# A change to a kernel

A Trainium2 kernel in raw Bass. Each change is traced through the code before it is run; then its result is given, and at the end why.

## The inputs

From the reference program:

~~~python
D_MODEL = 1024
BATCH = 1
SEQ = 1024
DEPTH = 1
DEC_BATCH = 8
DEC_SEQ = 1
PAST_LEN = 4096
PAGE_SIZE = 128
MLA_HEADS = 8
Q_LORA = 384
KV_LORA = 256
QK_NOPE = 64
QK_ROPE = 32
V_HEAD = 64
Q_BLOCK = 128
RET_HEADS = 4
RET_DK = 128
RET_DV = 256
RET_CHUNK = 128
PEER_HEADS = 8
N_KEYS = 128
N_EXPERTS = N_KEYS * N_KEYS
PEER_DQ = 256
PEER_TOPK = 16
PEER_BLOCK = 128
ROPE_BASE = 10000.0
EPS = 1e-6
IN_WIDTH = Q_LORA + KV_LORA + QK_ROPE + 2 * RET_HEADS * RET_DK + 2 * RET_HEADS * RET_DV + 2 * D_MODEL
kernel_name = 'hybrid_mla_retention_peer_step'
_drawn_inputs = setup_inputs
def setup_inputs(seed: int = 0) -> dict:
    key = jax.random.key(seed)
    ks = jax.random.split(key, 24)
    f32 = jnp.float32
    n_pages = PAST_LEN // PAGE_SIZE
    n_phys = (DEC_BATCH * n_pages * 5) // 4
    def nrm(k, shape, scale):
        return jax.random.normal(k, shape, f32) * scale
    def gain(k, shape):
        return 1.0 + 0.02 * jax.random.normal(k, shape, f32)
    page_table = jax.random.permutation(ks[5], n_phys)[: DEC_BATCH * n_pages].reshape(DEC_BATCH, n_pages).astype(jnp.int32)
    return {
        'x_prompt': nrm(ks[0], (BATCH, SEQ, D_MODEL), 1.0),
        'x_sample': nrm(ks[1], (DEC_BATCH, DEC_SEQ, D_MODEL), 1.0),
        'cache_ckv': nrm(ks[2], (DEPTH, n_phys, PAGE_SIZE, KV_LORA), 1.0),
        'cache_krope': nrm(ks[3], (DEPTH, n_phys, PAGE_SIZE, QK_ROPE), 1.0),
        'state_ret': nrm(ks[4], (DEPTH, DEC_BATCH, RET_HEADS, RET_DK, RET_DV), RET_DK ** -0.5),
        'page_table': page_table,
        'attn_norm_g': gain(ks[6], (DEPTH, D_MODEL)),
        'w_in': nrm(ks[7], (DEPTH, D_MODEL, IN_WIDTH), D_MODEL ** -0.5),
        'q_norm_g': gain(ks[8], (DEPTH, Q_LORA)),
        'w_uq': nrm(ks[9], (DEPTH, Q_LORA, MLA_HEADS * (QK_NOPE + QK_ROPE)), Q_LORA ** -0.5),
        'kv_norm_g': gain(ks[10], (DEPTH, KV_LORA)),
        'w_uk': nrm(ks[11], (DEPTH, KV_LORA, MLA_HEADS, QK_NOPE), KV_LORA ** -0.5),
        'w_uv': nrm(ks[12], (DEPTH, KV_LORA, MLA_HEADS, V_HEAD), KV_LORA ** -0.5),
        'ret_norm_g': gain(ks[13], (DEPTH, RET_HEADS * RET_DV)),
        'w_oa': nrm(ks[14], (DEPTH, MLA_HEADS * V_HEAD, D_MODEL), (MLA_HEADS * V_HEAD) ** -0.5),
        'w_ob': nrm(ks[15], (DEPTH, RET_HEADS * RET_DV, D_MODEL), (RET_HEADS * RET_DV) ** -0.5),
        'w_out': nrm(ks[16], (DEPTH, D_MODEL, D_MODEL), D_MODEL ** -0.5),
        'ffn_norm_g': gain(ks[17], (DEPTH, D_MODEL)),
        'peer_w_q': nrm(ks[18], (DEPTH, D_MODEL, PEER_HEADS * PEER_DQ), D_MODEL ** -0.5),
        'peer_sub_keys': nrm(ks[19], (DEPTH, 2, PEER_HEADS, N_KEYS, PEER_DQ // 2), (PEER_DQ // 2) ** -0.5),
        'peer_u': nrm(ks[20], (DEPTH, N_EXPERTS, D_MODEL), D_MODEL ** -0.5),
        'peer_v': nrm(ks[21], (DEPTH, N_EXPERTS, D_MODEL), PEER_HEADS ** -0.5),
        'final_norm_g': gain(ks[22], (D_MODEL,)),
    }
def setup_inputs(seed=0):
    import zlib
    import numpy as np
    out = dict(_drawn_inputs(seed))
    spreads = {}
    factors = {'cache_krope': 2.79,
     'q_norm_g': 8.0,
     'kv_norm_g': 2.738,
     'ret_norm_g': 10.425,
     'final_norm_g': 7.679,
     'ffn_norm_g': 4.343}
    for name, (base, spread) in spreads.items():
        noise = np.random.default_rng([zlib.crc32(name.encode()), seed]).standard_normal(out[name].shape)
        drawn = base * np.exp(spread * noise) if base else spread * noise
        out[name] = __import__('jax').numpy.asarray(drawn.astype(out[name].dtype))
    for name, factor in factors.items():
        out[name] = (out[name] * factor).astype(out[name].dtype)
    return out
~~~

## The kernel

This version passes the check below. Parts that the changes do not touch are left out, as marked.

~~~python
from contextlib import ExitStack
import numpy as np
import concourse.bass as bass
from concourse import mybir
ALU = mybir.AluOpType
ACT = mybir.ActivationFunctionType
F32 = mybir.dt.float32
I32 = mybir.dt.int32
U32 = mybir.dt.uint32
AX = mybir.AxisListType.X
ds = bass.ds
P = 128
EPS = 1e-6
ROPE_BASE = 10000.0
TOPK = 16
NEG = -1e30
# ... lines 17 to 21 left out
        self.sem, self.per = sem, per
    def wait(self, eng, t, k=None):
        value = t * self.per + (self.per if k is None else k)
        if isinstance(value, int) and value <= 0:
            return
        eng.wait_ge(self.sem, value)
class Link:
    def __init__(self, sem):
        self.sem, self.k = sem, 0
# ... lines 31 to 34 left out
    def mark(self, ins):
        ins.then_inc(self.sem, 1)
        self.k += 1
    def join(self, eng):
        eng.wait_ge(self.sem, self.k)
class Jobs:
    def __init__(self, filled, drained, order, banks, blocks, before=None):
        self.filled, self.drained, self.banks, self.before, self.blocks = filled, drained, banks, before, blocks
# ... lines 43 to 47 left out
    def bank(self, t, name, i=0):
        return self.banks[(self.at[t, name] + i) % len(self.banks)]
    def may_fill(self, pe, t, name, i=0):
        j = self.at[t, name] + i
        if self.before is not None and j < len(self.banks):
            pe.wait_ge(self.before.drained, self.before.total)
        if j >= len(self.banks):
            pe.wait_ge(self.drained, j + 1 - len(self.banks))
    def wait_filled(self, eng, t, name, i=0):
        assert name not in self.blocks
        eng.wait_ge(self.filled, self.fills[t, name] + i + 1)
    def wait_drained(self, eng, t, name, i=0):
        if t >= 0:
            eng.wait_ge(self.drained, self.at[t, name] + i + 1)
def program(nc, a, out, const):
    _, SEQ, D = a["x_prompt"].shape
    NB = a["x_sample"].shape[0]
    _, NPHYS, PAGE, KVL = a["cache_ckv"].shape
    ROPE = a["cache_krope"].shape[3]
    _, _, RH, RDK, RDV = a["state_ret"].shape
    NPAGES = a["page_table"].shape[1]
    QL = a["q_norm_g"].shape[1]
    NH = a["w_uk"].shape[2]
    NOPE = a["w_uk"].shape[3]
    VH = a["w_uv"].shape[3]
    _, _, PH, NK, PD = a["peer_sub_keys"].shape
    assert PAGE == P and NK == P and PD == P and RDK == P and D == 1024 and NB == 8
    HD = NOPE + ROPE
    T = SEQ // P
    KC = D // P
    QC = QL // P
    SCALE = float(HD) ** -0.5
# ... lines 80 to 104 left out
    for t, part in order:
# ... lines 106 to 111 left out
    with ExitStack() as ctx:
        def sb(name, words, dt=F32):
            return ctx.enter_context(nc.sbuf_tensor(name, [P, words], dt))
        def sem(name):
            return ctx.enter_context(nc.semaphore(name))
        def signal(name, per=1):
            return Signal(sem(name), per)
        def grid(ap, n):
            return ap.rearrange("p (a b) -> p a b", a=n)
        ident = sb("ident", P)
# ... lines 122 to 127 left out
        decay_t = sb("decay_t", RH * P)
        q_decay = sb("q_decay", RH * P)
# ... lines 130 to 138 left out
        KV = sb("KV", max(NH * SEQ, NPAGES * KVL) + max(T * NH * VH, NPAGES * ROPE + 3072))
        VAT = max(NH * SEQ, NPAGES * KVL)
# ... lines 141 to 155 left out
        WK = sb("WK", max(4 * D, NPAGES * P) + 8)
        sc = [WK[:, 0:D], WK[:, 3 * D:4 * D]]
        pt = WK[:, D:2 * D]
        maskb = WK[:, 2 * D:3 * D]
        xn2 = maskb
        xload = WK[:, 3 * D:4 * D]
        oa = WK[:, 3 * D:4 * D]
        rqk = WK[:, 3 * D:4 * D]
        rqt, rqd, rkt, kd = (WK[:, i * 512:(i + 1) * 512] for i in range(4))
        at = WK[:, 3 * D:3 * D + 512]
        wide = sb("wide", 2 * D)
        t2, oret = wide[:, 0:D], wide[:, D:2 * D]
        qb = sb("qb", NH * HD)
# ... lines 169 to 172 left out
        stat = sb("stat", 16)
        nr = sb("nr", 48)
        mx, nmx, sums = sb("mx", NH), sb("nmx", NH), sb("sums", NH)
# ... lines 176 to 185 left out
        i0, i1 = sb("i0", P), sb("i1", P)
        gs = sb("gs", 2 * PH)
        cuts = [0]
        def cut(words):
            cuts.append(cuts[-1] + words)
# ... lines 191 to 208 stand in the diff
        p_sel = decay_t[:, 2 * P:2 * P + NB + TOPK]
        p_tmp = decay_t[:, 3 * P:4 * P]
        p_idf, p_wt, p_dots, p_ga, p_gb, p_coef = (q_decay[:, i * PH:(i + 1) * PH] for i in range(6))
        p_selc = q_decay[:, P:P + PH * NB]
        p_id = pe_id[T % 2][:, 0:PH]
        p_x = t2
        p_u = [rows[:, i * D:(i + 1) * D] for i in range(4)] + [WK[:, i * D:(i + 1) * D] for i in range(4)]
        p_v = [KV[:, i * D:(i + 1) * D] for i in range(7)] + [xt[:, :]]
        PS = ctx.enter_context(nc.psum_tensor("PS", [P, 8 * 512], F32))
        bank = [PS[:, i * 512:(i + 1) * 512] for i in range(8)]
# ... lines 219 to 237 left out
        A = Jobs(sem("act_filled"), sem("act_drained"), a_order, bank[0:3], blocks)
        DJ = Jobs(sem("dve_filled"), sem("dve_drained"),
                 [(t, n, c) for t in range(T) for n, c in (("retA", 1), ("stateU", 1), ("score", NH), ("out", 2), ("pscore", 2))],
                 [PS[:, 4 * 512:6 * 512]], blocks)
        KJ = Jobs(sem("keys_filled"), sem("keys_drained"), [(0, "keys", 4)], bank[0:4], blocks)
        s_names = [("xT", 2), ("linA", NA), ("qlT", 1), ("ckT", 1), ("rqT", 1), ("uq", NU), ("qnT", 1), ("qrT", 1),
                   ("ukT", 4), ("qabs", 1), ("rg", 2), ("bT", 2), ("ob", 2), ("ovT", 1), ("oa", 2), ("gate", 4),
                   ("mT", 2), ("x2T", 2), ("wq", 4), ("pqT", 4)]
        AS = Jobs(sem("s_act_filled"), sem("s_act_drained"), [(0, n, c) for n, c in s_names], bank[0:2], blocks, A)
        DS = Jobs(sem("s_dve_filled"), sem("s_dve_drained"), [(0, "out", 2), (0, "pscore", 2)], [PS[:, 4 * 512:6 * 512]],
# ... lines 248 to 280 left out
        NPAIR = PH * TOPK
        on_pe = []
        for n in range(T * NPAIR):
            turn = (n + LAG) % NPAIR // 2
            busy = n + LAG < (T - 1) * NPAIR and any(a <= turn < b for a, b in VECTOR_TURNS)
# ... lines 286 to 293 left out
        turn_of = {turn: i for i, turn in enumerate(turns)}
# ... lines 295 to 320 left out
        s_state_new = signal("s_state_new")
        s_state_stored = [sem(f"s_state_stored{i}") for i in range(3)]
        s_masked = signal("s_masked", 2)
        s_outer = signal("s_outer")
        s_oret = signal("s_oret")
        s_zero = sem("s_zero")
# ... lines 327 to 338 stand in the diff
        s_rowm = signal("s_rowm")
        s_diff = signal("s_diff")
# ... lines 341 to 348 stand in the diff
        s_pv_new = signal("s_pv_new")
        s_osc = signal("s_osc")
        s_ot_filled = signal("s_ot_filled")
        s_ota = signal("s_ota")
        s_ov_filled = sem("s_ov_filled")
# ... lines 354 to 408 left out
                sp_blocks(sp, t + 1, "linA")
        def sp_store_y(sp, t, n=P):
            y_ready.wait(sp, t)
            dst = (out["y_p"][0][ds(t * P, P), :] if n == P else out["y_s"].rearrange("b s d -> (b s) d"))
            sp.dma_start(dst, xr[t % 2][0:n, :]).then_inc(y_stored, 16)
# ... lines 414 to 419 stand in the diff
        def s_state_buf(b):
            at_ = VAT + NPAGES * ROPE + b % 3 * RH * RDV
            return KV[:, at_:at_ + RH * RDV]
        def sp_sample(sp):
# ... lines 424 to 427 left out
            def load_pages(g):
                _, numbers = nc.values_load_multi_w_load_instructions(
                    pages_reg[0:1, 4 * g:4 * g + 4], engines=[mybir.EngineType.SP], min_val=0, max_val=NPHYS - 1)
                if g >= PAGE_SLOTS:
                    sp.wait_ge(s_pv.sem, g - PAGE_SLOTS + 1)
                for k, page in enumerate(numbers):
                    sp.dma_start(page_at(g)[:, k * KVL:(k + 1) * KVL],
                                 a["cache_ckv"][0][ds(page, 1)].rearrange("o p c -> (o p) c")).then_inc(s_pages[g % PAGE_SLOTS], 16)
                    sp.dma_start(krope_at(g)[:, k * ROPE:(k + 1) * ROPE],
                                 a["cache_krope"][0][ds(page, 1)].rearrange("o p c -> (o p) c")).then_inc(s_pages[g % PAGE_SLOTS], 16)
            for b in range(2):
                load_state(b)
            for b in range(NB):
                if b + 2 < NB:
                    s_oret.wait(sp, b - 1)
                    if b >= 1:
                        sp.wait_ge(s_state_stored[(b + 2) % 3], 16 * ((b + 2) // 3))
                    load_state(b + 2)
                for c in range(NCH):
                    if c * NB // NCH == b:
                        load_pages(c)
                s_state_new.wait(sp, b)
                sp.dma_start(out["ret_s"][0][b:b + 1].rearrange("o h d e -> d (o h) e"),
                             s_state_buf(b).rearrange("p (h e) -> p h e", h=RH)).then_inc(s_state_stored[b % 3], 16)
# ... lines 452 to 456 left out
            for i in range(3):
                sp.wait_ge(s_state_stored[i], 16 * len(range(i, NB, 3)))
            for g in range(NCH, NB * NCH):
                load_pages(g)
            sp.wait_ge(s_pv.sem, NB * NCH - 4)
        @block.sync
        def _(sp):
            n = 0
            for dst, src in ((ident[:, :], const["ident"]), (decay_t[:, :], const["decay"]), (q_decay[:, :], const["q_decay"]),
# ... lines 466 to 498 left out
            for i in range(3):
                sp.wait_ge(s_state_stored[i], 16 * len(range(i, NB, 3)))
# ... lines 501 to 638 left out
                        last = nc.tensor.matmul(DD.bank(tj, "score", h)[:, i:i + w], qt[0:HD, h * P:(h + 1) * P],
                                                key_t[0:HD, h, i:i + w], start=True, stop=True)
# ... lines 641 to 712 left out
        def pe_sample(pe):
            q_roped.wait(pe, T)
            AS.may_fill(pe, 0, "qnT")
            for h in range(NH):
                last = nc.tensor.transpose(AS.bank(0, "qnT")[0:NOPE, h * NB:(h + 1) * NB], qb[0:NB, h * HD:h * HD + NOPE],
                                           ident[0:NB, 0:NB])
            last.then_inc(AS.filled, 1)
            AS.may_fill(pe, 0, "qrT")
            for h in range(NH):
                nc.tensor.transpose(AS.bank(0, "qrT")[0:ROPE, h * NB:(h + 1) * NB], qb[0:NB, h * HD + NOPE:(h + 1) * HD],
                                    ident[0:NB, 0:NB])
            krope_ready.wait(pe, T)
            nc.tensor.transpose(AS.bank(0, "qrT")[0:ROPE, NH * NB:(NH + 1) * NB], knat[0:NB, NOPE:HD],
                                ident[0:NB, 0:NB]).then_inc(AS.filled, 1)
            pe.wait_ge(DJ.drained, DJ.total)
            heads_normed.wait(pe, T - 1)
            def outer(b):
                s_masked.wait(pe, b, 1)
                for h in range(RH):
                    last = nc.tensor.matmul(PS[:, 4 * 512 + h * RDV:4 * 512 + (h + 1) * RDV], kmb[b % 2][0:NB, h * P:(h + 1) * P],
# ... lines 733 to 746 left out
            for i in range(4):
                AS.may_fill(pe, 0, "ukT", i)
                for k in range(4):
                    g = 4 * i + k
                    last = nc.tensor.transpose(AS.bank(0, "ukT", i)[0:NOPE, k * P:(k + 1) * P],
                                               uk[:, (g % 2) * 512 + (g // 2) * NOPE:(g % 2) * 512 + (g // 2 + 1) * NOPE], ident[:, :])
                last.then_inc(AS.filled, 1)
            AS.wait_drained(pe, 0, "ukT", 3)
            AS.may_fill(pe, 0, "qabs")
            for g in range(2 * NH):
                last = nc.tensor.matmul(AS.bank(0, "qabs")[:, ((g % 2) * NH + g // 2) * NB:((g % 2) * NH + g // 2 + 1) * NB],
                                        ukt[0:NOPE, g * P:(g + 1) * P],
                                        psq[0:NOPE, (g // 2) * NB:(g // 2 + 1) * NB], start=True, stop=True)
            last.then_inc(AS.filled, 1)
# ... lines 761 to 780 stand in the diff
                        bank[6][0:1, 420:420 + NH],
                        t2[:, (3 + part) * P + b:(3 + part) * P + b + 1] if part < 2 else nkr[0:ROPE, b:b + 1],
# ... lines 783 to 828 stand in the diff
                                                stop=(c == NCH - 1 and j > 0))
                    last.then_inc(s_pv.sem, 1)
                if b == 0:
# ... lines 832 to 846 stand in the diff
                    last = nc.tensor.matmul(bank[6][0:NB, h * VH:(h + 1) * VH], ota[:, (c * NH + h) * NB:(c * NH + h + 1) * NB],
                                            uv[:, c * 512 + h * VH:c * 512 + (h + 1) * VH], start=(c == 0), stop=(c == 1))
            last.then_inc(s_ov_filled, 1)
        ukt = WK[:, 0:2 * NH * P]
        psq = rt
# ... lines 852 to 868 left out
        def _(pe):
            pe.wait_ge(const_in, 16 * CONST_LOADS)
            pe.wait_ge(setup_in, 16)
            for i in range(4):
                transposes(KJ, 0, pe, "keys", i, [rows[:, (4 * i + k) * P:(4 * i + k + 1) * P] for k in range(4)])
            pe.wait_ge(KJ.drained, 4)
# ... lines 875 to 884 left out
            nc.tensor.transpose(bank[3][:, 0:NB], p_owner, ident[0:NB, 0:NB])
            nc.tensor.transpose(bank[3][:, NB:NB + TOPK], p_rank, ident[0:TOPK, 0:TOPK])
# ... lines 887 to 899 left out
        def act_block(act, J, t, tj, name, i, emit):
# ... lines 901 to 903 left out
            emit(J.bank(tj, name, i)).then_inc(J.drained, 1)
            yield name
        def act_drain(act, J, tj, name, i, emit):
            J.wait_filled(act, tj, name, i)
            emit(J.bank(tj, name, i)).then_inc(J.drained, 1)
        copy = nc.scalar.copy
        def act_copy(dst, scale=1.0):
            return lambda b: nc.scalar.activation(dst, b, ACT.Copy, scale=scale)
        def act_gained(act, J, tj, name, i, dst, gain, count=4):
            J.wait_filled(act, tj, name, i)
            b = J.bank(tj, name, i)
            for k in range(count):
                g = count * i + k
                last = nc.scalar.activation(dst[:, g * P:(g + 1) * P], b[:, k * P:(k + 1) * P], ACT.Copy,
                                            scale=gain[:, g:g + 1])
            last.then_inc(J.drained, 1)
# ... lines 920 to 935 left out
        def act_front(act, t, sample=False):
# ... lines 937 to 941 left out
            act_drain(act, J, tj, "ckT", 0, lambda b: nc.scalar.activation(t2[:, 3 * P:5 * P], b[:, 0:2 * P], ACT.Copy))
            act_drain(act, J, tj, "rqT", 0, lambda b: nc.scalar.activation(rqt, b, ACT.Copy))
            if not sample:
                act_drain(act, J, tj, "rkT", 0, lambda b: nc.scalar.activation(rkt, b, ACT.Copy, scale=float(RDK) ** -0.5))
                act_drain(act, J, tj, "knat", 0, lambda b: nc.scalar.activation(
                    knat[:, :].rearrange("p (h d) -> p h d", h=NH)[:, :, 0:NOPE], b.rearrange("p (h d) -> p h d", h=NH), ACT.Copy))
                act_drain(act, J, tj, "value", 0, lambda b: nc.scalar.activation(
# ... lines 949 to 957 left out
            else:
                for i in range(2):
# ... lines 960 to 964 left out
                    last.then_inc(J.drained, 1)
                yield "reto"
            ret_negmean.wait(act, t)
            for h in range(RH):
                last = nc.scalar.activation(junk[:, h * RDV:(h + 1) * RDV],
                                            oret[:, h * RDV:(h + 1) * RDV], ACT.Square,
                                            bias=rstat[:, RH + h:RH + h + 1], accum_out=rstat[:, 2 * RH + h:2 * RH + h + 1])
# ... lines 972 to 974 left out
            for h in range(RH):
                nc.scalar.activation(oret[:, h * RDV:(h + 1) * RDV], oret[:, h * RDV:(h + 1) * RDV], ACT.Identity,
                                     bias=rstat[:, RH + h:RH + h + 1],
                                     scale=rstat[:, 3 * RH + h:3 * RH + h + 1]).then_inc(ret_normed.sem, 1)
# ... lines 979 to 982 left out
            else:
                for i in range(2):
                    act_drain(act, J, tj, "keyT", i, lambda b: nc.scalar.activation(
                        KV[0:HD, 0:NH * SEQ].rearrange("p (h s) -> p h s", h=NH)[:, 4 * i:4 * i + 4, ds(t * P, P)],
                        b[0:HD, :].rearrange("p (h s) -> p h s", h=4), ACT.Copy))
                for i in range(2):
                    act_drain(act, J, tj, "qT", i, lambda b: nc.scalar.activation(qt[0:HD, 4 * i * P:4 * (i + 1) * P], b[0:HD, :], ACT.Copy))
                yield "keys"
                groups = prob_groups(t)
                for h in range(NH):
# ... lines 993 to 996 left out
                    for i in range(groups):
                        w = min(512, (t + 1) * P - i * 512)
                        act_drain(act, J, tj, "probT", groups * h + i,
                                  lambda b: nc.scalar.activation(pt[:, i * 512:i * 512 + w], b[:, 0:w], ACT.Copy))
                    yield "head"
            for i in range(2):
# ... lines 1003 to 1008 left out
                nc.scalar.activation(WK[:, D + i * BW:D + (i + 1) * BW], b[:, 0:BW], ACT.Copy).then_inc(J.drained, 1)
# ... lines 1010 to 1015 left out
            act_drain(act, J, tj, "ovT", 0, lambda b: nc.scalar.activation(t2[:, 0:512], b, ACT.Copy))
# ... lines 1017 to 1019 left out
            for i in range(4):
                yield from act_block(act, J, t, tj, "gate", i,
                                     lambda b: nc.scalar.activation(WK[:, i * BW:(i + 1) * BW], b[:, 0:BW], ACT.Tanh, scale=0.5))
            for i in range(2):
                act_drain(act, J, tj, "mT", i, lambda b: nc.scalar.activation(t2[:, 4 * i * P:4 * (i + 1) * P], b, ACT.Copy, scale=0.5))
# ... lines 1025 to 1027 left out
            for i in range(2):
                act_drain(act, J, tj, "x2T", i, lambda b: nc.scalar.activation(xt[:, 4 * i * P:4 * (i + 1) * P], b, ACT.Copy))
            yield "x2"
            for i in range(4):
# ... lines 1032 to 1039 left out
                nc.scalar.activation(z[:, i * BW:(i + 1) * BW], b[:, 0:BW], ACT.Copy).then_inc(J.drained, 1)
                yield "wq"
            for i in range(4):
                act_drain(act, J, tj, "pqT", i, lambda b: nc.scalar.activation(WK[:, 4 * i * P:4 * (i + 1) * P], b, ACT.Copy))
# ... lines 1044 to 1049 left out
            for i, at_ in enumerate(LIN_A_YIELDS if sample else act_linA(act, t + 1)):
                if i == 11:
                    top_shifted.wait(act, t)
                    nc.scalar.activation(gw[:, :], gw[:, :], ACT.Exp).then_inc(top_exp.sem, 1)
                yield at_
            yield "end"
        junk = WK[:, 3 * D:4 * D]
        def act_sample(act):
            act_drain(act, AS, 0, "qnT", 0, lambda b: nc.scalar.activation(psq[0:NOPE, 0:NH * NB], b[0:NOPE, 0:NH * NB], ACT.Copy))
            AS.wait_filled(act, 0, "qrT")
            nc.scalar.activation(nkr[0:ROPE, :], AS.bank(0, "qrT")[0:ROPE, NH * NB:(NH + 1) * NB], ACT.Copy)
            for j in range(4):
                last = nc.scalar.activation(qr4[32 * j:32 * (j + 1), :], AS.bank(0, "qrT")[0:ROPE, 0:NH * NB], ACT.Copy)
            last.then_inc(AS.drained, 1)
            for b in range(NB):
                yield "ret"
            s_masked.wait(act, NB - 1)
# ... lines 1067 to 1073 stand in the diff
                last = nc.scalar.activation(oret[0:NB, h * RDV:(h + 1) * RDV],
                                            bank[6 if h < 2 else 2][0:NB, (h % 2) * RDV:(h % 2 + 1) * RDV], ACT.Copy,
                                            accum_out=rstat[0:NB, h:h + 1])
            last.then_inc(s_ret_sum, 1)
# ... lines 1078 to 1128 stand in the diff
            link(dve, V.tensor_scalar(y.bitcast(I32), x.bitcast(I32), -0.5, RSQRT_MAGIC, ALU.mult, ALU.add))
            for _ in range(3):
                link(dve, V.scalar_tensor_tensor(out=u, in0=y, scalar=-0.5, in1=y, op0=ALU.mult, op1=ALU.mult))
                link(dve, V.tensor_tensor(u, u, x, ALU.mult))
                link(dve, V.scalar_tensor_tensor(out=y, in0=u, scalar=1.5, in1=y, op0=ALU.add, op1=ALU.mult))
            return y
        def spread(ap, n, width):
            return ap.unsqueeze(2).broadcast_to([P, n, width])
        def over(ap, n, width):
            return ap.unsqueeze(1).broadcast_to([P, n, width])
        def rotate(dve, link, src, dst, tmp_a, tmp_b, n, half, cos, nsin, sin):
            a4 = tmp_a.rearrange("p (n c d) -> p n c d", n=n, c=2)
            b4 = tmp_b.rearrange("p (n c d) -> p n c d", n=n, c=2)
            link.mark(V.tensor_tensor(a4[:, :, 0, :], src[:, :, 0:half], over(cos, n, half), ALU.mult))
            link.mark(V.tensor_tensor(a4[:, :, 1, :], src[:, :, half:2 * half], over(cos, n, half), ALU.mult))
            link.mark(V.tensor_tensor(b4[:, :, 0, :], src[:, :, half:2 * half], over(nsin, n, half), ALU.mult))
# ... lines 1145 to 1149 left out
        def top16(dve, link, src, n, width, vals, idx):
            def every(f):
                for g in range(n):
                    link.mark(f(g, src[:, g * width:(g + 1) * width], slice(g * TOPK, g * TOPK + 8), slice(g * TOPK + 8, (g + 1) * TOPK)))
                link.join(dve)
# ... lines 1155 to 1164 left out
        def dve_x_norm(dve, t):
            link = fd
            x_in.wait(dve, t)
            link(dve, V.tensor_tensor_reduce(out=WK[:, 0:D], in0=xload, in1=xload, scale=1.0, scalar=0.0, op0=ALU.mult,
                                             op1=ALU.add, accum_out=stat[:, 0:1]))
            link(dve, V.tensor_scalar(stat[:, 0:1], stat[:, 0:1], 1.0 / D, EPS, ALU.mult, ALU.add))
            r = rsqrt(dve, link, stat[:, 0:1], 1, nr)
            V.tensor_scalar(xload, xload, r, None, ALU.mult).then_inc(x_normed.sem, 1)
        def dve_front(dve, t, sample=False):
# ... lines 1174 to 1216 left out
            else:
                J.wait_drained(dve, tj, "rqT")
                V.tensor_tensor(rqd, rqt, q_decay[:, :], ALU.mult).then_inc(q_decayed.sem, 1)
                DD.wait_filled(dve, tj, "retA")
                k_decayed.wait(dve, t)
                V.tensor_tensor(at, DD.bank(tj, "retA")[:, 0:512], decay_t[:, :], ALU.mult).then_inc(DD.drained, 1)
# ... lines 1223 to 1225 left out
                for h in range(RH):
                    hs = slice(h * RDV, (h + 1) * RDV)
                    ins = V.scalar_tensor_tensor(out=state[:, hs], in0=state[:, hs], scalar=const["chunk_decay"][h],
# ... lines 1229 to 1231 left out
                ins.then_inc(DD.drained, 1)
# ... lines 1233 to 1245 left out
            if not sample:
                for h in range(NH):
                    DD.wait_filled(dve, tj, "score", h)
# ... lines 1249 to 1254 left out
                    V.tensor_tensor_reduce(out=sc[h % 2][:, 0:w], in0=DD.bank(tj, "score", h)[:, 0:w], in1=maskb[:, 0:w],
                                           scale=1.0, scalar=NEG * 2, op0=ALU.add, op1=ALU.max,
                                           accum_out=mx[:, h:h + 1]).then_inc(DD.drained, 1)
                    DD.wait_drained(dve, tj, "score", h)
                    V.tensor_scalar(nmx[:, h:h + 1], mx[:, h:h + 1], -SCALE, None, ALU.mult).then_inc(max_ready.sem, 1)
# ... lines 1260 to 1281 left out
            for i in range(2):
# ... lines 1283 to 1285 left out
                V.tensor_tensor(xin[:, i * 512:(i + 1) * 512], DD.bank(tj, "out", i)[:, 0:512], xin[:, i * 512:(i + 1) * 512],
                                ALU.add).then_inc(DD.drained, 1)
# ... lines 1288 to 1305 left out
            for i in range(2):
                DD.wait_filled(dve, tj, "pscore", i)
                V.tensor_tensor(wide[:, i * D:(i + 1) * D].rearrange("p (g k) -> p g k", g=PH),
                                DD.bank(tj, "pscore", i).rearrange("p (g k) -> p g k", g=PH),
                                spread(r[:, i:2 * PH:2], PH, P), ALU.mult).then_inc(DD.drained, 1)
# ... lines 1311 to 1320 left out
            for a0, na, nb, at_ in CORNER:
                link.mark(V.tensor_tensor(cand.rearrange("p (h c) -> p h c", h=PH)[:, :, at_:at_ + na * nb].rearrange("p h (a b) -> p h a b", a=na),
                                          sv0[:, :, a0:a0 + na].unsqueeze(3).broadcast_to([P, PH, na, nb]),
                                          sv1[:, :, 0:nb].unsqueeze(2).broadcast_to([P, PH, na, nb]), ALU.add))
            link.join(dve)
# ... lines 1326 to 1329 left out
            V.tensor_tensor(gw[:, :].rearrange("p (h k) -> p h k", h=PH), ts_[:, :].rearrange("p (h k) -> p h k", h=PH),
                            ts_[:, :].rearrange("p (h k) -> p h k", h=PH)[:, :, 0:1].broadcast_to([P, PH, TOPK]),
# ... lines 1332 to 1334 left out
            oh = WK[:, 0:P * TOPK]
            oh4 = oh.rearrange("p (h k a) -> p h k a", h=PH, k=TOPK)
            top_shifted.wait(dve, t)
            link.mark(V.tensor_copy(dif3[:, :, 0:1], sif3[0][:, :, 0:1]))
            link.mark(V.tensor_tensor(dif3[:, :, 1:TOPK], sif3[0][:, :, 1:TOPK], sif3[0][:, :, 0:TOPK - 1], ALU.subtract))
            link(dve, V.tensor_copy(tf[:, :], tp[:, :]))
            for which, (op, edges, table, dst) in enumerate(((ALU.is_ge, starts16, dif3, i0), (ALU.is_equal, iota16, sif3[1], i1))):
                if which == 1:
                    link.mark(V.tensor_scalar(i1[:, :], tf[:, :], float(CORNER[1][3]), 2.0, ALU.is_ge, ALU.mult))
# ... lines 1344 to 1352 left out
                link(dve, V.tensor_tensor(oh4, oh4, table.unsqueeze(2).broadcast_to([P, PH, TOPK, TOPK]), ALU.mult))
                link(dve, V.tensor_reduce(dst[:, :], oh.rearrange("p (s a) -> p s a", s=P), AX, ALU.add))
                yield "linA"
            link(dve, V.scalar_tensor_tensor(out=i0[:, :], in0=i0[:, :], scalar=float(NK), in1=i1[:, :], op0=ALU.mult, op1=ALU.add))
            link.mark(V.tensor_copy(eid[:, :], i0[:, :]))
            top_exp.wait(dve, t)
            link(dve, V.tensor_reduce(gs[:, 0:PH], gw[:, :].rearrange("p (h k) -> p h k", h=PH), AX, ALU.add))
# ... lines 1360 to 1363 left out
            yield "end"
        def A_job_read(dve, t, h):
            A.wait_filled(dve, t, "probT", prob_groups(t) * (h + 1) - 1)
        def dve_sample_ret(dve):
            AS.wait_drained(dve, 0, "rqT")
# ... lines 1369 to 1378 stand in the diff
            def mask(b):
                s_outer.wait(dve, b - 2)
                V.tensor_scalar(kmb[b % 2][0:NB, :], rqk[0:NB, RH * P:2 * RH * P], ret_eye[0:NB, b:b + 1], None,
                                ALU.mult).then_inc(s_masked.sem, 1)
                s_oret.wait(dve, b - 2)
                V.tensor_tensor(qmb[b % 2].rearrange("p (h b) -> p h b", h=RH),
                                rqt.rearrange("p (h c) -> p h c", h=RH)[:, :, 0:NB],
                                diag8[:, b * NB:(b + 1) * NB].unsqueeze(1).broadcast_to([P, RH, NB]), ALU.mult).then_inc(s_masked.sem, 1)
            mask(0)
            for b in range(NB):
# ... lines 1389 to 1392 left out
                for h in range(RH):
                    hs = slice(h * RDV, (h + 1) * RDV)
                    last = V.scalar_tensor_tensor(out=s_state_buf(b)[:, hs], in0=s_state_buf(b)[:, hs], scalar=const["gamma"][h],
                                                  in1=PS[:, 4 * 512 + h * RDV:4 * 512 + (h + 1) * RDV], op0=ALU.mult, op1=ALU.add)
                last.then_inc(s_state_new.sem, 1)
# ... lines 1398 to 1419 stand in the diff
                                snew.unsqueeze(1).broadcast_to([1, 4, 32]), ALU.max).then_inc(s_rowm.sem, 1)
                s_rowm.wait(dve, b)
                s_exp.wait(dve, b - 1)
# ... lines 1423 to 1434 stand in the diff
            V.tensor_copy(qb[0:NB, 0:NH * VH], bank[6][0:NB, :]).then_inc(heads_normed.sem, 1)
        def dve_experts(dve):
            link = pdl
            for step in range(STEPS):
                if step < T * NPAIR:
                    g, k = divmod(step, TOPK)
                    wait_row(dve, "u", step)
                    row, at_ = row_slot("u", step), g % 2 * TOPK + k
                    V.tensor_tensor_reduce(out=row, in0=row, in1=px[:, :], scale=1.0, scalar=0.0, op0=ALU.mult,
                                           op1=ALU.add, accum_out=dots[:, at_:at_ + 1]).then_inc(u_used.sem, 1)
# ... lines 1445 to 1489 left out
        def dve_experts_sample(dve):
            link = pdl
            y = xr[T % 2]
            V.tensor_copy(p_owner.rearrange("p (b k) -> p b k", b=NB),
                          ident[0:NB, 0:NB].unsqueeze(2).broadcast_to([NB, NB, TOPK])).then_inc(p_built, 1)
            V.tensor_copy(p_rank.rearrange("p (b k) -> p b k", b=NB),
                          ident[0:TOPK, 0:TOPK].unsqueeze(1).broadcast_to([TOPK, NB, TOPK])).then_inc(p_built, 1)
# ... lines 1497 to 1538 left out
        def act_experts(act):
            for step in range(STEPS):
                if step % TOPK == 0 and TOPK <= step <= T * NPAIR:
                    g = step // TOPK - 1
                    gelu_in.wait(act, 0, g + 1)
                    nc.scalar.activation(gb_[:, :], ga_[:, :], ACT.Tanh, scale=GELU_C).then_inc(gelu_tanh.sem, 1)
# ... lines 1545 to 1555 left out
        def _(act):
            act.wait_ge(const_in, 16 * CONST_LOADS)
            for i in range(4):
                KJ.wait_filled(act, 0, "keys", i)
                nc.scalar.activation(keys_t[:, 4 * i * P:4 * (i + 1) * P], KJ.bank(0, "keys", i), ACT.Copy).then_inc(KJ.drained, 1)
# ... lines 1561 to 1568 left out
            nc.scalar.activation(p_x[:, :], PS[:, 6 * 512:8 * 512], ACT.Copy).then_inc(p_rows_out, 1)
            act.wait_ge(p_gelu_in, 1)
            nc.scalar.activation(p_gb, p_ga, ACT.Tanh, scale=GELU_C).then_inc(p_tanh, 1)
# ... lines 1572 to 1596 left out
PAGE_SLOTS = 12
# ... lines 1598 to 1602 left out
LAG = 20
# ... lines 1604 to 1606 left out
def _constants(seq, past, rope, rdk, rh, nb):
# ... lines 1608 to 1618 left out
    q_decay = np.broadcast_to(np.exp((i[None, :] + 1.0) * lg[:, None])[None], (P, rh, P))
# ... lines 1620 to 1631 left out
def kernel(**inputs):
# ... lines 1633 to 1644 left out
    _, _, page, kvl = inputs["cache_ckv"].shape
# ... lines 1646 to 1655 left out
    out = {n: nc.dram_tensor(f"out_{n}_dram", s, _mybir.dt.from_np(_np.dtype("float32")), kind="ExternalOutput").ap()
           for n, s in outs.items()}
# ... lines 1658 to 1660 left out
~~~

## The check

Each version is built for the chip and then run in the instruction-level simulator with its race detector on. The run must end, and the outputs must be finite and agree with the reference within bounds. A version can fail by a data race, a semaphore race, a deadlock, NaN or inf, wrong values, a read of memory that it has not written, or a refusal by the build. The simulator fills memory that was never written with NaN and refuses most reads of bytes that still belong to an earlier tile.

## Change 1, to the kernel above

~~~diff
--- before.py
+++ after.py
@@ -191,18 +191,17 @@
             assert cuts[-1] <= NH * P
             return qt[:, cuts[-2]:cuts[-1]]
         qabs = cut(2 * NH * NB)
-        qr4 = cut(NH * NB)
+        qrep = qb[:, 0:9 * NH * NB]
+        qr4 = qrep[:, 8 * NH * NB:9 * NH * NB]
         nkr = cut(NB)
         qmb = [cut(RH * NB) for _ in range(2)]
         ota = cut(2 * NH * NB)
         o_sc = cut(KVL)
-        qsc = cut(2 * 32)
-        qsr = cut(P)
+        qsc = [decay_t[:, 0:9 * 32], q_decay[:, 0:9 * 32]]
         sel4 = cut(P)
         kmb = [WK[:, 512 * (i + 1):512 * (i + 2)] for i in range(2)]
         rowm, snew, drow = (rt[0:1, NH * NB + 32 * i:NH * NB + 32 * (i + 1)] for i in range(3))
         rowm4, pnew4 = (rt[0:1, NH * NB + 96 + P * i:NH * NB + 96 + P * (i + 1)] for i in range(2))
-        blockmask = stat[:, 8:12]
         flat = WK[0:1, 2 * D:4 * D]
         p_owner = decay_t[0:NB, 0:P]
         p_rank = decay_t[0:TOPK, P:2 * P]
@@ -327,12 +326,11 @@
         s_ret_sum = sem("s_ret_sum")
         s_setup = sem("s_setup")
         s_flat = sem("s_flat")
-        s_staged = signal("s_staged", 2)
+        s_staged = signal("s_staged")
         NCH = NPAGES // 4
         s_pages = [sem(f"s_pages{i}") for i in range(PAGE_SLOTS)]
         s_new_filled = signal("s_new_filled")
-        s_kt_filled = signal("s_kt_filled", 3 * NCH)
-        s_kt_drained = signal("s_kt_drained", 3 * NCH)
+        s_turned = signal("s_turned", NCH)
         s_sc_filled = signal("s_sc_filled", NCH)
         s_max = signal("s_max")
         s_mrow = signal("s_mrow")
@@ -341,8 +339,7 @@
         s_mcol = signal("s_mcol")
         s_nm = signal("s_nm")
         s_exp = signal("s_exp", 2)
-        s_pt_filled = signal("s_pt_filled", 2)
-        s_pt_drained = signal("s_pt_drained", 2)
+        s_pt = signal("s_pt")
         s_l_filled = signal("s_l_filled")
         s_weight = signal("s_weight")
         s_pv = signal("s_pv", NCH)
@@ -414,6 +411,9 @@
         def page_at(g):
             i = g % PAGE_SLOTS
             return KV[:, i * 4 * KVL:(i + 1) * 4 * KVL] if i < NCH else wbuf[:, (i - NCH) * 4 * KVL:(i - NCH + 1) * 4 * KVL]
+        turned = [KV[:, VAT + PAGE_SLOTS * P + i * 1152:VAT + PAGE_SLOTS * P + (i + 1) * 1152] for i in range(2)]
+        def scores_at(b):
+            return 4 * 512 if b % 2 == 0 else 0
         def krope_at(g):
             i = g % PAGE_SLOTS
             return KV[:, VAT + i * 4 * ROPE:VAT + (i + 1) * 4 * ROPE]
@@ -761,20 +761,22 @@
             AS.wait_drained(pe, 0, "qabs")
             pe.wait_ge(s_ret_sum, 1)
         def pe_sample_attention(pe):
-            ktb = [KV[:, VAT + PAGE_SLOTS * P + i * 1152:VAT + PAGE_SLOTS * P + (i + 1) * 1152] for i in range(2)]
-            pe.wait_ge(s_setup, 1)
-            def turn(b, c):
-                g = b * NCH + c
-                pe.wait_ge(s_pages[g % PAGE_SLOTS], 8 * 16 * (g // PAGE_SLOTS + 1))
-                for part in range(2):
-                    s_kt_drained.wait(pe, b, 3 * c + part - 2)
-                    for k in range(4):
-                        last = nc.tensor.transpose(bank[part][:, k * P:(k + 1) * P],
-                                                   page_at(g)[:, k * KVL + part * P:k * KVL + (part + 1) * P], ident[:, :])
-                    last.then_inc(s_kt_filled.sem, 1)
-                s_kt_drained.wait(pe, b, 3 * c)
-                nc.tensor.transpose(bank[2][:, 0:P], krope_at(g), ident[:, :]).then_inc(s_kt_filled.sem, 1)
-            def attend(b):
+            def score(b, c):
+                s_turned.wait(pe, b, c + 1)
+                if c == 0:
+                    s_staged.wait(pe, b)
+                    s_exp.wait(pe, b - 2)
+                blocks_of = turned[c % 2][:, 0:4 * KVL].rearrange("p (j k m) -> p k j m", j=4, m=32)
+                at_ = scores_at(b) + c * P
+                for k in range(9):
+                    for q in range(4):
+                        quarter = slice(32 * q, 32 * (q + 1))
+                        last = nc.tensor.matmul(
+                            PS[quarter, at_:at_ + P], qsc[b % 2][quarter, k * 32:(k + 1) * 32],
+                            blocks_of[quarter, k] if k < 8 else turned[c % 2][quarter, 4 * KVL:4 * KVL + P],
+                            start=(k == 0), stop=(k == 8))
+                last.then_inc(s_sc_filled.sem, 1)
+            def new_key(b):
                 s_ota.wait(pe, b - 1)
                 for part in range(3):
                     last = nc.tensor.matmul(
@@ -783,46 +785,20 @@
                         qabs[:, part * NH * NB + b:(part + 1) * NH * NB:NB] if part < 2 else qr4[0:ROPE, b:NH * NB:NB],
                         start=(part == 0), stop=(part == 2))
                 last.then_inc(s_new_filled.sem, 1)
-                def score(c):
-                    s_kt_drained.wait(pe, b, 3 * c + 3)
-                    if c == 0:
-                        s_staged.wait(pe, b)
-                        s_pt_drained.wait(pe, b - 1)
-                    for part in range(3):
-                        for j in range(4):
-                            last = nc.tensor.matmul(
-                                PS[32 * j:32 * (j + 1), 4 * 512 + c * P:4 * 512 + (c + 1) * P],
-                                qsc[:, part * 32:(part + 1) * 32] if part < 2 else qsr[:, 32 * j:32 * (j + 1)],
-                                ktb[c % 2][:, part * 512 + j * P:part * 512 + (j + 1) * P] if part < 2 else ktb[c % 2][:, 1024:1024 + P],
-                                start=(part == 0), stop=(part == 2))
-                    last.then_inc(s_sc_filled.sem, 1)
-                for c in range(NCH):
-                    if 1 < c + 1 < NCH:
-                        turn(b, c + 1)
-                    score(c)
-                    if c < NCH - 2:
-                        yield "page"
+            def maxima(b):
                 s_max.wait(pe, b)
                 nc.tensor.transpose(bank[6][0:1, 256:256 + P], mx[:, 0:1], ident[:, :]).then_inc(s_mrow.sem, 1)
-                if b + 1 < NB:
-                    turn(b + 1, 0)
+            def max_column(b):
                 s_rowm.wait(pe, b)
                 nc.tensor.matmul(bank[6][:, 384:385], rowm4, ident[0:1, 0:1], start=True, stop=True).then_inc(s_mcol.sem, 1)
-                yield "page"
+            def totals(b):
                 s_exp.wait(pe, b)
-                for i in range(NCH):
-                    last = nc.tensor.transpose(bank[4 + i // 4][:, i % 4 * P:(i % 4 + 1) * P], WK[:, i * P:(i + 1) * P], ident[:, :])
-                    if i % 4 == 3:
-                        last.then_inc(s_pt_filled.sem, 1)
                 nc.tensor.matmul(bank[6][:, 392:393], sel4, sums[:, 0:1], start=True, stop=False)
                 nc.tensor.matmul(bank[6][:, 392:393], pnew4, ident[0:1, 0:1], start=False, stop=True).then_inc(s_l_filled.sem, 1)
-                yield "page"
-                if b + 1 < NB:
-                    turn(b + 1, 1)
+            def values(b):
                 s_weight.wait(pe, b)
+                s_pt.wait(pe, b)
                 for c in range(NCH):
-                    if c % 4 == 0:
-                        s_pt_drained.wait(pe, b, c // 4 + 1)
                     for j in range(4):
                         last = nc.tensor.matmul(bank[6][32 * j:32 * (j + 1), 0:KVL], WK[:, D + c * P + 32 * j:D + c * P + 32 * (j + 1)],
                                                 page_at(b * NCH + c)[:, j * KVL:(j + 1) * KVL], start=(c == 0),
@@ -832,15 +808,23 @@
                     pe.wait_ge(s_flat, 16)
                 nc.tensor.matmul(bank[6][0:32, 0:KVL], pnew4[:, 0:32], flat[:, b * KVL:(b + 1) * KVL], start=False,
                                  stop=True).then_inc(s_pv_new.sem, 1)
+            def outputs(b):
                 s_osc.wait(pe, b)
                 for c in range(2):
                     last = nc.tensor.matmul(bank[6][:, 400 + c * NH:400 + (c + 1) * NH], o_sc[:, c * P:(c + 1) * P], sel4[:, 0:NH],
                                             start=True, stop=True)
                 last.then_inc(s_ot_filled.sem, 1)
-            turn(0, 0)
-            turn(0, 1)
+            pe.wait_ge(s_setup, 1)
             for b in range(NB):
-                yield from attend(b)
+                for c in range(NCH):
+                    if c == NCH - 2:
+                        new_key(b)
+                    score(b, c)
+                    if b > 0 and c < 5:
+                        (maxima, max_column, totals, values, outputs)[c](b - 1)
+                    yield "page"
+            for stage in (maxima, max_column, totals, values, outputs):
+                stage(NB - 1)
             s_ota.wait(pe, NB - 1)
             for h in range(NH):
                 for c in range(2):
@@ -1067,7 +1051,14 @@
             s_outer.wait(act, NB - 1)
             for i in range(4):
                 act_drain(act, AS, 0, "ukT", i, lambda b: nc.scalar.activation(ukt[0:NOPE, 4 * i * P:4 * (i + 1) * P], b[0:NOPE, :], ACT.Copy))
-            act_drain(act, AS, 0, "qabs", 0, lambda b: nc.scalar.activation(qabs[:, :], b[:, 0:2 * NH * NB], ACT.Copy))
+            AS.wait_filled(act, 0, "qabs")
+            nc.scalar.activation(qabs[:, :], AS.bank(0, "qabs")[:, 0:2 * NH * NB], ACT.Copy)
+            for q in range(4):
+                for i in range(4):
+                    last = nc.scalar.activation(
+                        qrep[32 * q:32 * (q + 1), 0:8 * NH * NB].rearrange("p (c k n) -> p c k n", c=2, k=4)[:, :, i],
+                        AS.bank(0, "qabs")[32 * i:32 * (i + 1), 0:2 * NH * NB].rearrange("p (c n) -> p c n", c=2), ACT.Copy)
+            last.then_inc(AS.drained, 1)
             s_oret.wait(act, NB - 1)
             act.wait_ge(s_zero, 2)
             for h in range(RH):
@@ -1078,51 +1069,36 @@
         def act_sample_attention(act):
             AS.wait_drained(act, 0, "qabs")
             act.wait_ge(s_setup, 1)
-            ktb = [KV[:, VAT + PAGE_SLOTS * P + i * 1152:VAT + PAGE_SLOTS * P + (i + 1) * 1152] for i in range(2)]
-            for i in range(3):
-                act.wait_ge(s_state_stored[i], 16 * len(range(i, NB, 3)))
-            def keys(b, c):
-                for part in range(3):
-                    w = 512 if part < 2 else P
-                    s_kt_filled.wait(act, b, 3 * c + part + 1)
-                    s_sc_filled.wait(act, b, c - 1)
-                    nc.scalar.activation(ktb[c % 2][:, part * 512:part * 512 + w], bank[part][:, 0:w],
-                                         ACT.Copy).then_inc(s_kt_drained.sem, 1)
-            def attend(b):
-                s_sc_filled.wait(act, b, 0)
-                nc.scalar.activation(qsc.rearrange("p (c m) -> p c m", c=2)[:, :, 0:NH],
-                                     qabs.rearrange("p (c h b) -> p c h b", c=2, h=NH)[:, :, :, b], ACT.Copy).then_inc(s_staged.sem, 1)
-                for c in range(NCH):
-                    if 1 < c + 1 < NCH:
-                        keys(b, c + 1)
-                    if c < NCH - 2:
-                        yield "page"
-                yield "page"
+            def stage_queries(b):
+                s_sc_filled.wait(act, b - 2)
+                nc.scalar.activation(qsc[b % 2].rearrange("p (k m) -> p k m", k=9)[:, :, 0:NH],
+                                     qrep.rearrange("p (k h b) -> p k h b", k=9, h=NH)[:, :, :, b], ACT.Copy).then_inc(s_staged.sem, 1)
+            def exponents(b):
                 s_nm.wait(act, b)
-                nc.scalar.activation(WK[:, 0:D], PS[:, 4 * 512:6 * 512], ACT.Exp, bias=nmx[:, 0:1], scale=SCALE,
+                s_pt.wait(act, b - 1)
+                nc.scalar.activation(WK[:, 0:D], PS[:, scores_at(b):scores_at(b) + 2 * 512], ACT.Exp, bias=nmx[:, 0:1], scale=SCALE,
                                      accum_out=sums[:, 0:1]).then_inc(s_exp.sem, 1)
                 s_diff.wait(act, b)
                 nc.scalar.activation(pnew4.rearrange("p (j m) -> p j m", j=4), drow.unsqueeze(1).broadcast_to([1, 4, 32]), ACT.Exp,
                                      scale=SCALE).then_inc(s_exp.sem, 1)
-                if b + 1 < NB:
-                    keys(b + 1, 0)
-                yield "page"
-                for i in range(2):
-                    s_pt_filled.wait(act, b, i + 1)
-                    s_pv.wait(act, b - 1)
-                    nc.scalar.activation(WK[:, D + i * 512:D + (i + 1) * 512], bank[4 + i], ACT.Copy).then_inc(s_pt_drained.sem, 1)
-                if b + 1 < NB:
-                    keys(b + 1, 1)
+            def scaled(b):
                 s_pv_new.wait(act, b)
                 s_weight.wait(act, b)
                 nc.scalar.activation(o_sc, bank[6][:, 0:KVL], ACT.Copy, scale=sums[:, 1:2]).then_inc(s_osc.sem, 1)
+            def turned_out(b):
                 s_ot_filled.wait(act, b)
                 nc.scalar.activation(ota.rearrange("p (c b) -> p c b", b=NB)[:, :, b], bank[6][:, 400:400 + 2 * NH],
                                      ACT.Copy).then_inc(s_ota.sem, 1)
-            keys(0, 0)
-            keys(0, 1)
+            stage_queries(0)
             for b in range(NB):
-                yield from attend(b)
+                for c in range(NCH):
+                    if b > 0 and c in (1, 3, 4):
+                        {1: exponents, 3: scaled, 4: turned_out}[c](b - 1)
+                    if c == NCH - 1 and b + 1 < NB:
+                        stage_queries(b + 1)
+                    yield "page"
+            for stage in (exponents, scaled, turned_out):
+                stage(NB - 1)
         V = nc.vector
         def rsqrt(dve, link, x, n, tmp):
             y, u = tmp[:, 0:n], tmp[:, n:2 * n]
@@ -1369,10 +1345,9 @@
             AS.wait_drained(dve, 0, "qrT")
             dve.wait_ge(s_zero, 2)
             link = fd
-            link.mark(V.memset(qsc, 0.0))
-            link.mark(V.memset(qsr, 0.0))
+            for i in range(2):
+                link.mark(V.memset(qsc[i], 0.0))
             link.mark(V.memset(snew, 0.0))
-            link.mark(V.tensor_reduce(blockmask, ident[:, :].rearrange("p (j m) -> p j m", j=4), AX, ALU.add))
             link(dve, V.tensor_reduce(sel4[:, 0:32], ident[:, :].rearrange("p (j m) -> p m j", j=4), AX, ALU.add))
             V.tensor_copy(sel4[:, 32:P].rearrange("p (j m) -> p j m", j=3),
                           sel4[:, 0:32].unsqueeze(1).broadcast_to([P, 3, 32])).then_inc(s_setup, 1)
@@ -1398,22 +1373,22 @@
                 yield "ret"
         def dve_sample(dve):
             link = fd
-            def one(b):
-                s_sc_filled.wait(dve, b, 0)
-                V.tensor_tensor(qsr.rearrange("p (j m) -> p j m", j=4)[:, :, 0:NH],
-                                qr4.rearrange("p (h b) -> p h b", h=NH)[:, :, b].unsqueeze(1).broadcast_to([P, 4, NH]),
-                                blockmask.unsqueeze(2).broadcast_to([P, 4, NH]), ALU.mult).then_inc(s_staged.sem, 1)
-                s_new_filled.wait(dve, b)
-                s_diff.wait(dve, b - 1)
-                link.mark(V.tensor_copy(snew[:, 0:NH], bank[6][0:1, 420:420 + NH]))
-                for c in range(NCH - 2):
-                    if c == 4:
-                        s_sc_filled.wait(dve, b, 4)
-                        link.mark(V.tensor_reduce(nr[:, 0:1], bank[4], AX, ALU.max))
-                    yield "page"
-                s_sc_filled.wait(dve, b)
-                link(dve, V.tensor_reduce(nr[:, 1:2], bank[5], AX, ALU.max))
+            def turn(g):
+                if g >= NB * NCH:
+                    return
+                dve.wait_ge(s_pages[g % PAGE_SLOTS], 8 * 16 * (g // PAGE_SLOTS + 1))
+                s_sc_filled.wait(dve, 0, g - 1)
+                V.transpose(turned[g % 2][:, 0:4 * KVL], page_at(g))
+                V.transpose(turned[g % 2][:, 4 * KVL:4 * KVL + P], krope_at(g)).then_inc(s_turned.sem, 1)
+            def half_max(b, i):
+                s_sc_filled.wait(dve, b, 4 * (i + 1))
+                at_ = scores_at(b) + i * 512
+                link.mark(V.tensor_reduce(nr[:, i:i + 1], PS[:, at_:at_ + 512], AX, ALU.max))
+            def maxima(b):
+                half_max(b, 1)
+                link.join(dve)
                 V.tensor_tensor(mx[:, 0:1], nr[:, 0:1], nr[:, 1:2], ALU.max).then_inc(s_max.sem, 1)
+            def row_maxima(b):
                 s_mrow.wait(dve, b)
                 link(dve, V.tensor_reduce(rowm, bank[6][0:1, 256:256 + P].rearrange("p (j m) -> p m j", j=4), AX, ALU.max))
                 V.tensor_tensor(rowm4.rearrange("p (j m) -> p j m", j=4), rowm.unsqueeze(1).broadcast_to([1, 4, 32]),
@@ -1423,12 +1398,30 @@
                 V.tensor_tensor(drow, snew, rowm4[:, 0:32], ALU.subtract).then_inc(s_diff.sem, 1)
                 s_mcol.wait(dve, b)
                 V.tensor_scalar(nmx[:, 0:1], bank[6][:, 384:385], -SCALE, None, ALU.mult).then_inc(s_nm.sem, 1)
-                yield "page"
-                yield "page"
+            def weights(b):
+                s_exp.wait(dve, b, 1)
+                s_pv.wait(dve, b - 1)
+                V.transpose(WK[:, D:2 * D], WK[:, 0:D]).then_inc(s_pt.sem, 1)
                 s_l_filled.wait(dve, b)
                 V.reciprocal(sums[:, 1:2], bank[6][:, 392:393]).then_inc(s_weight.sem, 1)
+            for i in range(3):
+                dve.wait_ge(s_state_stored[i], 16 * len(range(i, NB, 3)))
+            turn(0)
+            turn(1)
             for b in range(NB):
-                yield from one(b)
+                for c in range(NCH):
+                    if b > 0 and c < 3:
+                        (maxima, row_maxima, weights)[c](b - 1)
+                    if c == 4:
+                        half_max(b, 0)
+                    if c == NCH - 1:
+                        s_new_filled.wait(dve, b)
+                        s_diff.wait(dve, b - 1)
+                        link.mark(V.tensor_copy(snew[:, 0:NH], bank[6][0:1, 420:420 + NH]))
+                    turn(b * NCH + c + 2)
+                    yield "page"
+            for stage in (maxima, row_maxima, weights):
+                stage(NB - 1)
             dve.wait_ge(s_ov_filled, 1)
             V.memset(qb[:, :], 0.0).then_inc(s_zero, 1)
             dve.wait_ge(s_zero, 3)
~~~

### Trace

1. Hunks in order.
   - Buffers: `qrep`/`qr4` move into `qb`; `qsc` becomes two 288-word pieces of `decay_t` and `q_decay`; `qsr` and `blockmask` go.
   - Semaphores: `s_staged` drops to per 1; `s_turned` and `s_pt` replace the kt and pt pairs.
   - `turned` (two 1152-word pieces of `KV`) and `scores_at` (banks 4,5 or 0,1) are added.
   - PE: turning leaves, `score` becomes 36 matmuls per chunk, and the stages of sample b-1 run inside sample b.
   - ACT: fills `qrep`, stages queries, loses `keys` and the state waits.
   - DVE: memsets the new `qsc`; `turn`, `half_max`, `weights` are added.

2. Do `qrep` and `qsc` fit? `qb` has 8*96 = 768 words and `qrep` takes 9*64 = 576. `qsc` takes 288 of 512 words. `turned` ends at VAT+1536+2304 = VAT+3840, inside 1024+3072 = 4096.

3. Who writes `qrep`? `qr4` is `qb[:, 512:576]`, written from "qrT" on four quarters after `AS.wait_filled(act, 0, "qrT")`. The signalling transpose follows every PE read of `qb`, and the skill page "TensorE: Matmul & The Clock Gate" states matmuls complete in program order. Columns 0:512 are written by 16 copies: channel 128c+32i+r goes to k = 4c+i on every quarter, n = (h b). The last copy increments `AS.drained`, on which ACT and PE both wait. All nine blocks are written.

4. `qsc` memsets: earlier printed readers of `decay_t` and `q_decay` are DVE instructions, and DVE has since passed `DD.wait_drained(dve, tj, "score", h)`, whose increments come after those reads. The memsets are marked, `link(dve, V.tensor_reduce(sel4...))` joins, and the following copy raises `s_setup`; ACT waits for that before staging. Later `p_owner` reuses `decay_t`; DVE has by then passed `s_sc_filled.wait(dve, 7, 8)` = 64, so PE has finished reading `qsc`.

5. Arithmetic of the 32x32 transpose. The skill page "VectorE: DVE Perf Modes" says the DVE transposes independent 32x32 blocks. `turned[32q+r, (8j+k)*32+s]` = page j, token 32q+s, channel 32k+r. `blocks_of[quarter, k]` gives (j, s), 128 columns, against `qsc` block k on the same quarter. Output row 32q+h, column 32j+s is head h, page j, token 32q+s. The rope block k=8 has the same order. `weights` turns this to partition 32q+s, column D+128c+32j+h, exactly what `values` takes with page j. `sel4` sums over the four row groups, now token quarters, so the total is unchanged.

6. Accumulation: k=0 starts each of four quadrants, then k=1..8 add. Each q writes its own quadrant, so no start clears another group. Row tile q always pairs with output quadrant q, so two row tiles never share bank x quadrant. Moving operand [32,4,32] and output [32,128] both hold 128 elements; partitions come from dim 0.

7. Do score banks collide? b=0 uses 4,5; their last retention reader is DVE, ahead of `turn(0)`, which raises `s_turned`. b=1 uses 0,1 after "qabs" drained. b=2 waits `s_exp.wait(pe, 0)` = 2. ACT reads b-1's pair while PE writes the other. `half_max(b, 0)` waits 8b+4, after which PE writes only the second bank. After b=7, `totals(7)` waits 16, so later PE jobs in banks 0,1 are behind the ACT read.

8. Bank 6: `maxima(b)` waits `s_max`, raised after the DVE join covering the `snew` copy. `max_column` follows the row reduction, `totals` follows `s_exp` after `nmx`, `values` waits `s_weight` after the reciprocal, `outputs` waits `s_osc`, `new_key(b)` waits `s_ota(b-1)`. Each access by one engine is closed before the next engine's.

9. Buffer reuse.
   - `turn(g)` waits g-1 filled scores, covering score g-2 in the same slot: g=2 waits 1, g=63 waits 62.
   - `stage_queries(b)` waits 8(b-1), the previous user of its half.
   - `exponents(b)` waits `s_pt` = b before writing `WK[:, 0:D]`; `weights(b)` waits `s_pv` = 8b before `WK[:, D:2D]`, and 2b+1 for the exponent.
   - `snew`, `drow`, `pnew4`: copy behind `s_diff(b-1)`, drow behind `s_exp(b-1)`, the new pnew4 behind `s_mcol(b)`, which follows `values(b-1)` on PE.

10. Does `turn(0)` overwrite state that PE still reads? `turned[0]` covers VAT+1536 to 2688; state 7 lies at VAT+2048 to 3072. The state-store waits cover only the DMA, and `mask` waits only `s_oret` up to 5. PE's oret 7 reads the same bytes. ACT waits `s_oret.wait(act, NB - 1)` before the accumulator sums and `s_ret_sum`, then `ret_negmean.wait(act, t)` stands ahead of its attention part. The before-version's attention on DVE needed scores that ACT fed from there, so DVE must form the negated mean first, from those sums. Its exact wait line is left out; the printed chain puts oret 7 ahead of `turn(0)`.

11. Page slots: a reload of slot g waits `s_pv` >= g+1, and values(g) follows scores and hence the turn. PE no longer waits on `s_pages` but reaches it through `s_turned`. Krope slots 8 to 11 overlap state buffer 0 but load only after SP's state-store waits.

12. Deadlock at segment (b,2), b=1: `turn(12)` needs `s_pv` >= 1, given by `values(0)` in PE segment (1,3). PE needs `score(1,3)`, i.e. turned 12, index 11, issued by DVE in segment (1,1), plus `s_weight(0)` and `s_pt(0)`, raised by `weights(0)` ahead of `turn(12)`. No cycle here. `turn(11)` needs `s_pv` >= 0. For b=7, `turn(60)` needs 49, given by `values(6)`; `score(7,3)` needs index 59, whose load needs 48, given by `values(5)`. Expert work interleaved between PE segments 2 and 3 is left out; a cycle would need it to wait on DVE work behind `turn`. Nothing printed shows that.

13. Yield counts: each engine formerly gave 6+2 = 8 pages per sample and now gives NCH = 8. ACT's exponents in segment 1, scaled in 3, turned_out in 4 match PE segments 1, 3, 4, and staging at 7 precedes the next first score.

14. The riskiest new access is the DVE write to `turned` over state buffer 1, closed by the chain from `s_oret` through `s_ret_sum` and the mean. Lesser risks are the operand shape of the diagonal matmuls and the forward wait of step 12. No failure follows from the printed lines; the forecast is that the run completes and agrees.

Verdict before the run: it passes the check (chance of passing: 75 in 100).

### Result

The version passed the check. It also gave the right result on a Trainium2 chip.

## Why change 1 passed

A near version failed with a data race:

~~~text
RaceCondition: Single-core race (core 0)
WRITE(KV) without proper synchronization with prior op READ(KV) that updates s_state_stored0 to 48, but this WRITE only waited on s_state_stored0 >= 32. The prior op is SDMA packets on HWDGE queue of SP (qSPDynamicHW) engines 0,1,2,3,4,5,6,7,8,9,10,11,12,13,14,15 (#869 on engine 0).
Prior Instruction I-2189 :  SP DMACopy wait:S[s_state_new]>=7 out=[dt.float32@out_ret_s_dram_set+786432:[[256, 128], [32768, 4], [1, 256]]] in=[dt.float32@KV_set+9216:[[12288, 128], [256, 4], [1, 256]]] queue=qSPDynamicHW mode=Copy oob_is_err=True cce_op=AluOpType.bypass single_packet=False ant_dge_precooked=True  update:S[s_state_stored0]+=16
[cut]
~~~

From that version to this one:

~~~diff
--- before.py
+++ after.py
@@ -1070,6 +1070,4 @@
             AS.wait_drained(act, 0, "qabs")
             act.wait_ge(s_setup, 1)
-            for i in range(3):
-                act.wait_ge(s_state_stored[i], 16 * len(range(i, NB, 3)))
             def stage_queries(b):
                 s_sc_filled.wait(act, b - 2)
@@ -1407,4 +1405,6 @@
                 s_l_filled.wait(dve, b)
                 V.reciprocal(sums[:, 1:2], bank[6][:, 392:393]).then_inc(s_weight.sem, 1)
+            for i in range(3):
+                dve.wait_ge(s_state_stored[i], 16 * len(range(i, NB, 3)))
             turn(0)
             turn(1)
~~~

The easiest place to break is DVE's first write to `turned`, laid over the retention state buffers. With VAT = 8192, `turned[0]` spans words 9728 to 10880. State buffer 0 is 9216 to 10240 and buffer 1 is 10240 to 11264; `turned[1]` reaches buffers 1 and 2.

SP's store DMAs still read those buffers. What keeps the order is `dve.wait_ge(s_state_stored[i], 16 * len(range(i, NB, 3)))` in `dve_sample`, before `turn(0)`: thresholds 48, 48, 32.

Of the compute engines, the near version had this loop only on ACT, whose former `keys` wrote there; now DVE writes. Its message names a read of KV at 9216, `wait:S[s_state_new]>=7`, output offset 786432 = 6 × 131072: the store of state 6, which lifts `s_state_stored0` to 48. The racing write had only 32 behind it, likely inherited from SP's wait before `load_state(6)`. The message does not name the writer; it is likely `V.transpose` of `turn(0)`, which overlaps buffer 0 by 512 words.

The rule comes from the message and from the skill page on DMA: a DMA's full semaphore increment shows that it has completed. `s_state_new` only starts the store, and `s_oret` concerns PE. A wait on ACT orders DVE only if DVE later waits on ACT, directly or through another engine, which it need not before `turn(0)`. The near version was not run on a chip.

The trace in hindsight. The forecast was right. Step 10 reached the overlap and said the state-store waits "cover only the DMA"; that DMA is the hazard the near version met.

Step 14 is incomplete in "closed by the chain from `s_oret` through `s_ret_sum` and the mean": that chain orders PE's reads, while the store's reads are closed by the DVE waits of 48, 48, 32. Its "over state buffer 1" is also incomplete: `turned[0]` takes 512 words of buffer 0 and 640 of buffer 1.

The other printed counts hold on recount. Step 10 leaned on the left-out line before the negated mean, and step 12 on left-out expert code. The result settles the doubts about operand shape, that ordering and the forward wait for this version.

To carry over. When a change moves the writer of a reused buffer to another engine, check that the new writer itself, or something it waits on, has the full completion count of every DMA still reading those bytes, or of a later DMA on the same queue and the same SDMA engines. Compute the overlap for each old buffer, not only the last one used.
